# A change to a kernel

A Trainium2 kernel in Tile. Each change is traced through the code before it is run; then its result is given, and at the end why.

## The inputs

From the reference program:

~~~python
D_MODEL = 1024
BATCH = 1
SEQ = 256
DEPTH = 2
N_A_LAYERS = DEPTH // 2
N_B_LAYERS = DEPTH - N_A_LAYERS
SSM_EXPAND = 2
D_INNER = SSM_EXPAND * D_MODEL
SSM_HEAD_DIM = 64
SSM_HEADS = D_INNER // SSM_HEAD_DIM
SSM_GROUPS = 4
SSM_HEADS_PER_GROUP = SSM_HEADS // SSM_GROUPS
SSM_STATE = 128
SSM_CONV = 4
SSM_CHUNK = 128
SSM_CONV_DIM = D_INNER + 2 * SSM_GROUPS * SSM_STATE
SSM_IN_DIM = D_INNER + SSM_CONV_DIM + SSM_HEADS
ATT_HEAD_DIM = 64
ATT_HEADS = D_MODEL // (2 * ATT_HEAD_DIM)
ATT_V_DIM = 2 * ATT_HEAD_DIM
ATT_BLOCK = 128
K_DIM = ATT_HEADS * 2 * ATT_HEAD_DIM
V_TOTAL = ATT_HEADS * ATT_V_DIM
NUM_BUCKETS = 32
MAX_DISTANCE = 128
FFN_DIM = 256 * ((8 * D_MODEL // 3 + 255) // 256)
FFN_CONV = 3
EPS = 1e-6
DEPTH_2 = 1
N_HEADS = 8
HEAD_DIM = 64
N_KV_HEADS = 2
IDX_HEADS = 8
IDX_DIM = 64
TOPK_MAX = 256
Q_BLOCK = 64
N_BUCKETS = 32
D_RNN = D_MODEL
N_RNN_BLOCKS = 8
RNN_BLOCK = D_RNN // N_RNN_BLOCKS
RNN_CONV = 4
LRU_C = 8.0
D_FF = 2816
N_IN = 5448
def setup_inputs(seed=0):
    out = dict(first_inputs(seed))
    for name, value in second_inputs(seed + 1).items():
        if name != "x":
            out[name + "_2"] = value
    return out
def setup_inputs(seed=0):
    import zlib
    import numpy as np
    out = dict(_drawn_inputs(seed))
    spreads = {}
    factors = {'ssm_d': 3.976,
     'kv_ln_g': 3.937,
     'k_norm_g': 5.424,
     'attn_ln_g': 5.41,
     'q_norm_g': 5.448,
     'subln_g': 5.476,
     'ffn_ln_g': 2.894,
     'ffn_conv_b': 2.849,
     'g_mix_2': 4.929,
     'b_in_2': 6.929,
     'conv_rnn_b_2': 8.0,
     'b_rg_2': 61.268,
     'b_ig_2': 48.455,
     'g_ffn_2': 6.378,
     'conv_ffn_b_2': 33.894,
     'g_final_2': 7.986,
     'rel_bias_2': 3.173}
    for name, (base, spread) in spreads.items():
        noise = np.random.default_rng([zlib.crc32(name.encode()), seed]).standard_normal(out[name].shape)
        drawn = base * np.exp(spread * noise) if base else spread * noise
        out[name] = jnp.asarray(drawn.astype(out[name].dtype))
    for name, factor in factors.items():
        out[name] = (out[name] * factor).astype(out[name].dtype)
    return out
~~~

## The kernel

This version passes the check below. Parts that the changes do not touch are left out, as marked.

~~~python
import math
from collections import deque
from contextlib import ExitStack
import numpy as np
import concourse.bass as bass
import concourse.tile as tile
from concourse import mybir
F32 = mybir.dt.float32
F32R = mybir.dt.float32r
AF = mybir.ActivationFunctionType
ALU = mybir.AluOpType
AX = mybir.AxisListType
PSUM = bass.MemoryType.PSUM
DRAM = bass.MemoryType.DRAM
D, T, KT = 1024, 256, 8
# ... lines 16 to 18 left out
LAM_INIT = 0.8 - 0.6 * math.exp(-0.3)
NEG = -1e30
PHASES = ("mamba", "ffn0", "attn", "ffn1", "dsa", "ffn2")
CHUNK = 2048
SOLO = 3
# ... lines 24 to 32 stand in the diff
ADA_UNITS = {"ffn0": (20, 44, 0), "ffn0_out": (1, 16, 14), "attn": (5, 22, 16), "attn_out": (0, 1, 0), "ffn1": (20, 44, 8),
             "ffn1_out": (1, 16, 14), "dsa": (4, 58, 28), "dsa_out": (0, 1, 0), "ffn2": (12, 40, 16),
             "ffn2_out": (0, 1, 0)}
ADA_ORDER = list(range(8, 16)) + list(range(8)) + list(range(16, 48))
ATTN_ORDER = [("k", 0), ("q", 0), ("k", 1), ("q", 1), ("v", 0), ("v", 1), ("k", 2), ("q", 2),
# ... lines 38 to 40 left out
def _plan(phases):
    P = []
    def b8(src, c0, w=128):
        P.append((src, _rows(0, 8), [(c0, c0 + w)]))
    def down(src, nk):
        for m in range(8):
            k = 0
            while k < nk:
                n = min(8, nk - k)
                P.append((src, _rows(k, n), [(128 * m, 128 * m + 128)]))
                k += n
    def ffn(up, dn):
        for j in range(NF):
            b8(up, 128 * j)
            b8(up, FF + 128 * j)
        down(dn, NF)
    def forma(src, c0, n):
        for c in range(n):
            for h in range(2):
                P.append((src, _rows(4 * h, 4), [(c0 + 256 * c, c0 + 256 * c + 256)]))
    for ph in phases:
        if ph == "mamba":
            b8("ssm_in_w", 5120, 32)
            for t in range(8):
                b8("ssm_in_w", 4096 + 128 * t)
            for t in range(16):
                b8("ssm_in_w", 2048 + 128 * t)
            for t in range(16):
                b8("ssm_in_w", 128 * t)
            for m in range(AHEAD):
                P.append(("ssm_out_w", _rows(0, 8), [(128 * m, 128 * m + 128)]))
            for m in range(8):
                for k in range(0 if m >= AHEAD else 8, 16, 8):
                    P.append(("ssm_out_w", _rows(k, 8), [(128 * m, 128 * m + 128)]))
        elif ph == "ffn0":
            ffn("ffn_up_w0", "ffn_down_w0")
        elif ph == "ffn1":
            ffn("ffn_up_w1", "ffn_down_w1")
        elif ph == "attn":
# ... lines 80 to 82 left out
        elif ph == "dsa":
            w = "w_in_2"
            for t in range(4):
                P.append((w, _rows(0, 8), [(64 * t, 64 * t + 64), (64 * t + 256, 64 * t + 320)]))
# ... lines 87 to 94 left out
            for m in range(8):
                P.append(("w_o_attn_2", [[(64 * t, 64 * t + 64), (64 * t + 256, 64 * t + 320)] for t in range(4)],
                          [(128 * m, 128 * m + 128)]))
                P.append(("w_o_rnn_2", _rows(0, 8), [(128 * m, 128 * m + 128)]))
            down("w_out_2", 8)
        elif ph == "ffn2":
            ffn("w_up_2", "w_down_2")
    pieces = []
    for src, rows, cols in P:
        nk, nc_ = len(rows), sum(b - a for a, b in cols)
        pieces.append((src, rows, cols, nk, nc_))
    chunks = []
    for i, p in enumerate(pieces):
        n = p[3] * p[4]
        if len(chunks) < SOLO or chunks[-1]["n"] + n > CHUNK:
            off = chunks[-1]["off"] + chunks[-1]["n"] if chunks else 0
            chunks.append({"off": off, "n": 0, "p": []})
        chunks[-1]["p"].append((i, chunks[-1]["n"]))
        chunks[-1]["n"] += n
    return pieces, chunks
_PC = {}
_PN = [0]
def _param_layout():
# ... lines 118 to 131 left out
    add("g_ffn_2", 8); add("conv_ffn_w_2", 132); add("conv_ffn_b_2", 44); add("g_final_2", 8)
# ... lines 133 to 151 left out
class Net:
    NS = 5
    RB = 4
    def __init__(self, ctx, tc, a, phases, dbg=None):
# ... lines 156 to 163 left out
        P = lambda n, b, **k: ctx.enter_context(tc.tile_pool(name=n, bufs=b, **k))
        self.cp = P("const", 1)
        self.rawp = P("raw", self.RB)
        self.whp = P("wh", self.NS)
        self.wlp = P("wl", self.NS)
        self.xp = P("xn", 1)
        self.tp = P("tmp", 2)
        self.mm = P("mm", 3, space=PSUM)
        self.axp = P("ax", 5, space=PSUM)
        self.dr = P("dr", 1, space=DRAM)
        self.par = self.cp.tile([128, NPAR], F32, name="par")
        self.con = self.cp.tile([128, NCON], F32, name="con")
        self.x = self.cp.tile([128, 8, T], F32, name="x")
        self.half = self.cp.tile([128, 8], F32, name="half")
# ... lines 178 to 191 stand in the diff
        self.ns, self.nu = 0, 0
        self.bg = deque()
# ... lines 194 to 206 stand in the diff
        t = self.rawp.tile([128, CHUNK], F32, name="raw")
        self.nc.sync.dma_start(t[:, :c["n"]], bass.AP(tensor=w.tensor, offset=w.offset + 128 * c["off"],
                                                      ap=[[c["n"], 128], [1, c["n"]]]))
        self.raw[j] = t
# ... lines 211 to 214 left out
    def split(self, pool=False):
        i = self.ns
        if i >= len(self.pieces):
            return
        self.ns += 1
        nc = self.nc
        j, off = self.where[i]
        n = self.pieces[i][3] * self.pieces[i][4]
# ... lines 223 to 233 stand in the diff
        if i == self.chunks[j]["p"][-1][0]:
            del self.raw[j]
            if j + self.RB < len(self.chunks):
                self.load_chunk(j + self.RB)
    def piece(self, src):
        i = self.nu
        while self.ns <= i:
            self.split()
        self.nu += 1
        assert self.pieces[i][0] == src, (self.pieces[i], src)
        return self.spl.pop(i)
    def table(self, name):
        if name == self.tname:
            return
        self.tname = name
        p = self.nc.scalar.preload_act_table_set(name)
        for i in self.tuse:
            self.after(p, i)
        self.tload, self.tuse = p, [p]
    def after(self, later, earlier):
        self.tc.add_manual_dep(later.ins, earlier.ins.name,
                               mybir.DependencyInfo(mybir.DependencyClass.NoSync, mybir.DependencyReason.DATA),
                               reason="order of the tables")
    def act(self, out, in_, func, **k):
        i = self.nc.scalar.activation(out, in_, func, **k)
        self.after(i, self.tload)
        self.tuse.append(i)
# ... lines 261 to 265 left out
    def later(self, n, fn):
        self.q.append([n, fn])
    def step(self, bg=1):
        self.q, q = [], self.q
        for n, fn in q:
            if n <= 1:
                fn()
            else:
                self.q.append([n - 1, fn])
        for fn in self.sched.pop(self.now, ()):
            fn()
        self.now += 1
        self.since += 1
        lead = LEADS.get(self.part_of, ())
        lead = min(lead[self.since - 1] if self.since <= len(lead) else self.NS, self.cap)
        for _ in range(2):
            if self.ns < self.nu + lead:
                self.split(self.since in POOLED.get(self.part_of, ()))
        self.gate = None
        if self.adaq and self.rate is not None:
            a, b, n = ADA_UNITS[self.rate]
            if a <= self.now - self.rate_at < b:
                self.ada(n / (b - a))
        for _ in range(bg):
            if self.bg:
                self.bg.popleft()()
    def at(self, n, fn):
        assert n >= self.now
        self.sched.setdefault(n, []).append(fn)
    def rest(self):
        for n in sorted(self.sched):
            for fn in self.sched.pop(n):
                fn()
    def flush(self):
        while self.q:
            self.q, q = [], self.q
            for n, fn in q:
                if n <= 1:
                    fn()
                else:
                    self.q.append([n - 1, fn])
    def drain(self):
        while self.bg:
            self.bg.popleft()()
    def pipe(self, n, stages, first=None):
        order = list(range(len(stages)))[::-1]
        if first is not None:
            order.remove(first)
            order.insert(0, first)
        for t in range(n + len(stages) - 1):
# ... lines 316 to 319 left out
            self.bg.append(unit)
    def ps(self):
        return self.mm.tile([128, 512], F32, name="mm")
    def ax(self):
        return self.axp.tile([128, 512], F32, name="ax")
    def P(self, n, i=0, w=1):
        o, _ = _PC[n]
        return self.par[:, o + i:o + i + w]
    def mmB(self, out, src, kx, xh, xl, first, last, m=128):
        wh, wl = self.piece(src)
        n = len(kx)
        for a, k in enumerate(kx):
            h, l = wh[:, a * m:a * m + m], wl[:, a * m:a * m + m]
# ... lines 333 to 339 stand in the diff
        nc = self.nc
        nc.vector.memset(rw[:, :, :, T:T + 2].bitcast(F32), 0.0)
        nc.scalar.activation(rw[:, 0, :, T], sh, AF.Copy)
        nc.vector.tensor_tensor(rw[:, 1, :, T], sh, rw[:, 0, :, T].bitcast(F32), op=ALU.subtract)
# ... lines 344 to 362 stand in the diff
            if shift:
                c = self.tp.tile([128, 1], F32, name="rc", bufs=3)[0:m, :]
# ... lines 365 to 371 stand in the diff
        k = 0
        while k < nk:
            n = min(8, nk - k)
            self.mmB(pt, src, range(k, k + n), xh, xl, k == 0, k + n == nk, m)
            k += n
            if k >= nk:
                self.later(delay, lambda: post(pt))
            self.step(bg)
    def square(self, k, last=False):
# ... lines 381 to 394 stand in the diff
        for i, p in enumerate(parts):
            for tt in range(2):
                mm = nc.tensor.matmul(st[:, tt:tt + 1], p[:, tt * 128:tt * 128 + 128], self.ones,
                                 start=(i == 0 and tt == 0), stop=i == len(parts) - 1, skip_group_check=True)
                if behind is not None:
                    self.after(mm, behind)
        rs = self.tp.tile([128, 2], F32, name="rs")
# ... lines 402 to 413 stand in the diff
        self.nc.vector.tensor_tensor(l, y, h.bitcast(F32), op=ALU.subtract)
    def xn(self, i=0):
        h = self.xp.tile([128, 8, T], F32R, name=f"xh{i}")
        l = self.xp.tile([128, 8, T], F32R, name=f"xl{i}")
        return h, l
# ... lines 419 to 426 stand in the diff
                if self.part_of in DEFER:
                    self.at(self.now + k // DEFER[self.part_of], lambda k=k: part(k))
                else:
                    part(k)
        def part(k):
            y = self.tp.tile([128, T], F32, name="ny")
            nc.vector.scalar_tensor_tensor(y, self.x[:, k, :], g(k), self.rsb, op0=ALU.mult, op1=ALU.mult)
            if shift is None:
                self.split_act(y, h[:, k, :], l[:, k, :])
            else:
# ... lines 437 to 445 stand in the diff
        nc = self.nc
        if scale is None:
            nc.vector.tensor_tensor(self.x[:, m, :], pt, self.x[:, m, :], op=ALU.add)
        else:
# ... lines 450 to 455 stand in the diff
        if m == 7:
            self.cap = END_LEAD
    def start_dsa(self):
        nc, P = self.nc, self.P
# ... lines 460 to 462 left out
        self.act(la[:, 0], la[:, 0], AF.Exp, scale=-1.0)
# ... lines 464 to 470 left out
    def ada_in(self, stage):
        self.rate, self.rate_at = stage, self.now
    def ada_start(self, pool):
# ... lines 474 to 477 left out
        self.sc = pool.tile([128, D], F32, name="silu_c", bufs=1)
        c = self.a["c"]
        nc.sync.dma_start(self.sc, bass.AP(tensor=c.tensor, offset=c.offset, ap=[[0, 128], [1, D]]))
# ... lines 481 to 484 left out
    def ada_load(self):
        m, h = self.adal[self.adan]
        self.adan += 1
        t = self.adap.tile([128, D // 2], F32, name="ada")
        w = self.a["wada"]
        self.nc.sync.dma_start(t, bass.AP(tensor=w.tensor, offset=w.offset + (2 * m + h) * 65536,
                                          ap=[[D // 2, 128], [1, D // 2]]))
        self.adat.append(t)
    def ada(self, n):
        nc = self.nc
        self.due += n
        while self.adaq and self.due >= 1:
# ... lines 497 to 503 left out
            self.after(i, self.pace)
# ... lines 505 to 515 left out
    def mamba(self, pool, nxt):
        nc = self.nc
        P, ident = self.P, self.ident
        U = self.con[:, C_U:C_U + 128]
        SL = self.con[:, C_SL:C_SL + 128]
        rw = self.rw
        self.since, self.part_of = 0, "mamba"
        xh, xl = self.norm(lambda k: P("ssm_ln_g", k))
# ... lines 524 to 530 left out
        def post_dt(pt):
            s = tl("dtT", [32, T])
            nc.scalar.activation(s, pt, AF.Copy)
            p = self.ax()
            for c in range(2):
                nc.tensor.transpose(p[:, c * 32:c * 32 + 32], s[:, c * 128:c * 128 + 128], ident[0:32, 0:32])
            u = tl("dtu", [128, 2, 32])
            nc.vector.tensor_tensor(u, p[:, 0:64].rearrange("p (c h) -> p c h", c=2),
                                    P("dt_bias", 0, 32)[:, None, :].to_broadcast([128, 2, 32]), op=ALU.add)
# ... lines 540 to 542 left out
            self.act(e, e, AF.Exp, scale=-1.0)
# ... lines 544 to 552 left out
            nc.vector.scalar_tensor_tensor(av, dt, -1.0, ea[:, None, :].to_broadcast([128, 2, 32]),
                                           op0=ALU.mult, op1=ALU.mult)
            p = self.ax()
            nc.tensor.matmul(p[:, 0:64], U, av.rearrange("p c h -> p (c h)"), start=True, stop=True)
            nc.tensor.matmul(p[:, 64:96], SL, av[:, 0, :], start=True, stop=True)
            p2 = self.ax()
            for c in range(2):
                nc.tensor.matmul(p2[0:32, c * 128:c * 128 + 128], av[:, c, :], U, start=True, stop=True)
            nc.vector.tensor_copy(acs.rearrange("p c h -> p (c h)"), p[:, 0:96])
            nc.vector.tensor_scalar(nacs.rearrange("p c h -> p (c h)"), p[:, 0:64], -1.0, None, op0=ALU.mult)
            at = tl("acsT", [32, T])
            nc.vector.tensor_copy(at, p2[0:32, 0:T])
# ... lines 565 to 573 stand in the diff
                w = lambda k: P("ssm_conv_w", k * 24 + ct)
                nc.scalar.activation(cv, pt, AF.Identity, scale=w(3), bias=P("ssm_conv_b", ct))
                for d in range(1, 4):
                    nc.vector.scalar_tensor_tensor(cv[:, d:], pt[:, :T - d], w(3 - d), cv[:, d:],
                                                   op0=ALU.mult, op1=ALU.add)
                def act():
                    self.act(dest, cv, AF.Silu)
                    if cb is not None:
                        self.later(1, cb)
                self.later(1, act)
            return post
        def make_cb(g):
            p = self.ax()
# ... lines 587 to 589 left out
            pv = p[:, 0:384].rearrange("p (b l) -> p b l", b=3)
            nc.vector.tensor_tensor(CB[:, g, 0:2, :], pv[:, 0:3:2, :],
                                    U[:, None, :].to_broadcast([128, 2, 128]), op=ALU.mult)
            nc.scalar.activation(CB[:, g, 2, :], pv[:, 1, :], AF.Copy)
        for t in range(8):
# ... lines 595 to 601 stand in the diff
        for t in range(16):
            self.tileB("ssm_in_w", 8, xh, xl, conv_post(t, xs[:, t, :]))
        self.out("xs", xs)
        self.out("BC", BC)
# ... lines 606 to 621 left out
        def s1(t):
            a = ABC.pop(t)
# ... lines 624 to 631 left out
            p = self.ax()
            for c in range(2):
                nc.tensor.transpose(p[:, c * 128:c * 128 + 128], xs[:, t, c * 128:c * 128 + 128], ident)
            E[t] = (e, p)
        def s2(t):
            e, p = E.pop(t)
            xd = tl("xd", [128, 2, 2, 64], 3)
            nc.vector.tensor_tensor(xd, p[:, 0:256].rearrange("p (c h d) -> p c h d", c=2, h=2),
                                    dt[:, :, 2 * t:2 * t + 2].rearrange("p c (h o) -> p c h o", o=1).to_broadcast([128, 2, 2, 64]),
# ... lines 641 to 643 left out
            nc.vector.tensor_tensor(mv, e.rearrange("p b h l -> p h b l"),
                                    CB[:, t // 4, None].to_broadcast([128, 2, 3, 128]), op=ALU.mult)
            M[t], XD[t] = m, xd
        def s3(t):
            m, xd = M.pop(t), XD.pop(t)
            p = self.ax()
# ... lines 650 to 654 left out
        def s4(t):
            p = YP.pop(t)
            nc.vector.scalar_tensor_tensor(xs[:, t, :], xs[:, t, :], P("ssm_d", t), p[:, 0:256],
                                           op0=ALU.mult, op1=ALU.add)
        def zpost(t):
            def post(pt):
                z[t] = tl("z", [128, T], 10)
                self.act(z[t], pt, AF.Tanh, scale=0.5)
                nc.vector.scalar_tensor_tensor(z[t], z[t], 1.0, pt, op0=ALU.add, op1=ALU.mult)
            return post
        RS = {}
        def s5(t):
            nc.gpsimd.tensor_tensor(xs[:, t, :], xs[:, t, :], z[t], op=ALU.mult)
            nc.scalar.activation(z[t], xs[:, t, :], AF.Square)
# ... lines 669 to 671 left out
        def s6(t):
            if t % 4 < 3:
                return
            self.rstd_bc([z[t - 3], z[t]], 2048, bcast=False)
            RS[t] = self.rs
        def s7(t):
            if t % 4 < 3:
                return
            bc = self.bcast(RS[t])
            for i in range(t - 3, t + 1):
                h, l = yt(i)
                nc.vector.scalar_tensor_tensor(xs[:, i, :], xs[:, i, :], hg[:, i:i + 1], bc, op0=ALU.mult, op1=ALU.mult)
                nc.scalar.activation(h, xs[:, i, :], AF.Copy)
                (nc.gpsimd if i % 4 < 2 else nc.vector).tensor_tensor(l, xs[:, i, :], h.bitcast(F32), op=ALU.subtract)
        self.table("exp_and_others")
# ... lines 687 to 691 left out
        with self.tc.manual_schedule(engines={mybir.EngineType.PE}):
            for t in range(16):
                self.tileB("ssm_in_w", 8, xh, xl, zpost(t))
            pts = []
            for m in range(AHEAD):
                pt = (self.ps() if m < HELD else self.ax())[:, 0:T]
                pts.append(self.tileB_f("ssm_out_w", 0, 8, 16, yH, yL, pt=pt))
            self.cap = self.NS - HELD
            ws = []
            for m in range(HELD):
                ws.append(self.piece("ssm_out_w"))
# ... lines 703 to 705 left out
            self.flush()
# ... lines 707 to 712 left out
            self.cap = self.NS
            for m in range(HELD):
                self.later(1, lambda m=m: self.add_x(m, pts[m]))
            self.step()
        for m in range(HELD, 8):
            self.out_tile(m)
            post = lambda pt, m=m: self.add_x(m, pt)
            if m < AHEAD:
                self.tileB_f("ssm_out_w", 8, 16, 16, yH, yL, post, pts[m])
            else:
                self.tileB_f("ssm_out_w", 0, 16, 16, yH, yL, post)
        self.flush()
# ... lines 725 to 730 left out
    def tileB_f(self, src, k, end, nk, fh, fl, post=None, pt=None, bg=1):
        nc = self.nc
        if pt is None:
            pt = self.ps()[0:128, 0:T]
        while k < end:
            n = min(8, nk - k)
            wh, wl = self.piece(src)
            for a in range(n):
                h, l = wh[:, a * 128:a * 128 + 128], wl[:, a * 128:a * 128 + 128]
# ... lines 740 to 743 left out
            if k >= nk:
                self.later(1, lambda: post(pt))
            self.step(bg)
        return pt
    def ffn(self, pool, up, down, gs, cw, cb, gate_first, nxt, shift=None, scale=None):
        nc, P = self.nc, self.P
        rw = self.rw
        up_name = {"ffn_up_w0": "ffn0", "ffn_up_w1": "ffn1", "w_up_2": "ffn2"}[up]
        self.table("silu_and_others")
        self.ada_in(up_name)
        self.since, self.part_of = 0, "ffn"
        xh, xl = self.norm(gs, shift=shift)
# ... lines 756 to 758 left out
        def conv(j, half):
            ct = j + NF * half
            def post(pt):
                w = lambda k: P(cw, k * 44 + ct)
                c = pool.tile([128, T], F32, name=f"cv{half}", bufs=3)
                nc.scalar.activation(c, pt, AF.Identity, scale=w(2), bias=P(cb, ct))
# ... lines 765 to 768 left out
                if half == 1:
                    self.later(1, lambda: comb(j))
            return post
        def comb(j):
            g, u = (cv.pop((j, 0)), cv.pop((j, 1))) if gate_first else (cv.pop((j, 1)), cv.pop((j, 0)))
            self.act(g, g, AF.Silu)
            nc.vector.tensor_tensor(u, g, u, op=ALU.mult)
            self.later(1, lambda: self.split_act(u, hh[:, j, :], hl[:, j, :]))
        for j in range(NF):
            for half in range(2):
                if 2 * j + half < NRAW:
                    self.tileR(up, rw, shift is not None, conv(j, half))
                else:
                    self.tileB(up, 8, xh, xl, conv(j, half))
        self.flush()
        self.ada_in(up_name + "_out")
        nxt()
        for m in range(8):
            self.out_tile(m)
            self.tileB(down, NF, hh, hl, lambda pt, m=m: self.add_x(m, pt, scale and scale(m)))
        self.flush()
    def bias_scr(self, name):
# ... lines 791 to 793 left out
        def rows():
            p = self.ax()
            nc.tensor.matmul(p[0:8, 0:256], self.P(name, 0, 8)[0:32, :], self.con[0:32, C_OH:C_OH + 256],
                             start=True, stop=True)
            r = self.tp.tile([8, 384], F32, name="rev")
            nc.gpsimd.memset(r[:, 256:384], NEG)
            nc.scalar.activation(r[:, 0:256], p[0:8, 0:256], AF.Copy, scale=8.0)
# ... lines 801 to 811 left out
    def scores(self, ps, qk):
        nc = self.nc
        for a, b, n in ((0, 128, 128), (128, 384, 256)):
            for p, (q_, k_) in zip(ps, qk):
                nc.tensor.matmul(p[:, a:b], q_[:, a:a + 128], k_[:, 0:n], start=True, stop=True)
    def attn(self, pool, nxt):
        nc, P, ident = self.nc, self.P, self.ident
        tl = lambda n, s, b=1, d=F32: pool.tile(s, d, name=n, bufs=b)
        self.table("exp_and_others")
        self.ada_in("attn")
        self.since, self.part_of = 0, "attn"
# ... lines 823 to 835 left out
        rkv, rq = self.rw, self.rq
# ... lines 837 to 840 left out
        def tok(w, c):
            xh, xl = xop[w]
            src = "q_w" if w == "q" else "kv_w"
            pt = self.ps()
            ws = [self.piece(src) for _ in range(2)]
            for tt in range(2):
                s = slice(tt * 128, tt * 128 + 128)
                o = pt[:, tt * 256:tt * 256 + 256]
                for k in range(8):
                    wh, wl = ws[k // 4]
                    cs = slice(k % 4 * 256, k % 4 * 256 + 256)
                    nc.tensor.matmul(o, xh[:, k, s], wh[:, cs], start=k == 0, stop=False)
                    nc.tensor.matmul(o, xh[:, k, s], wl[:, cs], start=False, stop=False)
                    mm = nc.tensor.matmul(o, xl[:, k, s], wh[:, cs], start=False, stop=k == 7)
                if not norm:
                    self.rstd_bc([self.acc, self.sq7], D, bcast=False, behind=mm)
                    norm.append(self.rs)
                if tt == 1:
                    self.later(1, lambda: (v_post if w == "v" else qk_post)(w, c, pt))
                self.step(1)
        def v_post(w, c, pt):
            for tt in range(2):
                nc.scalar.activation(v[:, tt, c * 256:c * 256 + 256], pt[:, tt * 256:tt * 256 + 256], AF.Copy,
                                     scale=norm[0][:, tt:tt + 1])
        def qk_post(w, c, pt):
            u = tl("u" + w, [128, 2, 4, 64], 2)
            for tt in range(2):
                nc.scalar.activation(u[:, tt].rearrange("p h d -> p (h d)"), pt[:, tt * 256:tt * 256 + 256], AF.Copy,
                                     scale=norm[0][:, tt:tt + 1])
            sq = tl("usq", [128, 2, 4, 64], 1)
            nc.scalar.activation(sq.rearrange("p a h d -> p (a h d)"), u.rearrange("p a h d -> p (a h d)"), AF.Square)
            ss = tl("uss", [128, 8], 2)
            nc.vector.tensor_reduce(ss, sq.rearrange("p a h d -> p (a h) d"), axis=AX.X, op=ALU.add)
            self.rsqrt(ss, ss, 64)
            self.later(QK_LAG, lambda: qk_post2(w, c, u, ss))
        def qk_post2(w, c, u, ss):
            uf = u.rearrange("p a h d -> p (a h) d")
            nc.gpsimd.tensor_tensor(uf, uf, ss.rearrange("p (h o) -> p h o", o=1).to_broadcast([128, 8, 64]), op=ALU.mult)
# ... lines 879 to 940 left out
        def a5(h):
            p, ss = OS.pop(h)
            o = tl("o", [128, 2, 128], 2)
            nc.vector.tensor_tensor(o, p[:, 0:256].rearrange("p (a d) -> p a d", a=2),
                                    ss.rearrange("p (a o) -> p a o", o=1).to_broadcast([128, 2, 128]), op=ALU.mult)
            for qt in range(2):
                nc.tensor.transpose(p[:, 256 + qt * 128:qt * 128 + 384], o[:, qt, :], ident)
            y = self.tp.tile([128, T], F32, name="ny")
            nc.scalar.activation(y, p[:, 256:512], AF.Copy, scale=sg)
            self.split_act(y, oh[:, h, :], ol[:, h, :])
        t0 = self.now
        post = {wc: t0 + 2 * i + 2 for i, wc in enumerate(ATTN_ORDER)}
        runs, last = {}, 0
        for h in range(8):
            c = h // 2
            t = max(last + 1, max(post["k", c], post["q", c]) + QK_LAG)
            last = t
            for f in (a0, a1, a2, a3):
                runs.setdefault(t, []).append((f, h))
                t += 1
            t = max(t, post["v", c] + 1 + h % 2)
            runs.setdefault(t, []).append((a4, h))
            runs.setdefault(t + O_LAG, []).append((a5, h))
# ... lines 964 to 969 left out
        self.flush()
# ... lines 971 to 976 left out
        self.flush()
    def dsa(self, pool, nxt):
        nc, P, ident = self.nc, self.P, self.ident
# ... lines 980 to 984 left out
        rw = self.rw
        self.since, self.part_of = 0, "dsa"
        self.ada_in("dsa")
        xh, xl = self.norm(lambda k: gm[:, k:k + 1], shift=lambda k: self.mod[:, k:k + 1])
# ... lines 989 to 997 left out
        def biased(dest, bi, then=None):
            def post(pt):
                nc.scalar.activation(dest, pt, AF.Identity, bias=P("b_in_2", bi)[0:dest.shape[0], :])
                if then:
                    self.later(1, then)
            return post
        def v_tr():
            p = self.ax()
            for tt in range(2):
                nc.tensor.transpose(p[:, tt * 128:tt * 128 + 128], vT[:, tt * 128:tt * 128 + 128], ident)
            nc.scalar.activation(vt.rearrange("p a d -> p (a d)"), p[:, 0:256], AF.Copy)
        def ki_dup():
            kid = KID[0] = tl("vT", [128, T])
            nc.gpsimd.dma_start(kid[64:128, :], kw[0:64, :])
            p = self.ax()
            for tt in range(2):
                nc.tensor.transpose(p[:, tt * 8:tt * 8 + 8], kw[64:72, tt * 128:tt * 128 + 128], ident[64:72, 64:72])
            nc.vector.tensor_scalar(wi.rearrange("p a h -> p (a h)"), p[:, 0:16], 8 ** -0.5, None, op0=ALU.mult)
        for t in range(4):
            self.tileR(W, rw, True, biased(qT[:, t, :], t))
        self.tileB(W, 8, xh, xl, biased(kT, 4))
        self.tileB(W, 8, xh, xl, biased(vT, 5, v_tr))
        for t in range(4):
            self.tileB(W, 8, xh, xl, biased(qi[:, t, :], 6 + t))
        self.tileB(W, 8, xh, xl, biased(kw[0:72, :], 10, ki_dup), m=72)
# ... lines 1023 to 1026 left out
        def c0(h):
            if h % 2:
                return
            R[h], R[h + 1] = ps = [self.ax() for _ in range(2)]
            self.scores(ps, [(qi[0:64, h // 2, :], kw[0:64, :]), (qi[64:128, h // 2, :], KID[0][64:128, :])])
        def c1(h):
            p = R.pop(h)
            r = tl("at2", [128, 384], 2)
            nc.scalar.activation(r, p[:, 0:384], AF.Relu, scale=0.125)
# ... lines 1036 to 1058 left out
        def a0(i):
# ... lines 1060 to 1065 left out
            S[i], S[i + 1] = ps = [self.ax() for _ in range(2)]
            self.scores(ps, [(qT[b:b + 64, i // 2, :], kT[b:b + 64, :]) for b in (0, 64)])
        def a1(i):
            l = tl("L2", [128, 384], 2)
            nc.vector.tensor_tensor(l, S.pop(i)[:, 0:384], BI.pop(i)[:, 0, :], op=ALU.add)
# ... lines 1071 to 1079 left out
        def a2(i):
            l, sm = L.pop(i)
            nc.vector.reciprocal(sm, sm)
            p = self.ax()
            for b in range(3):
                nc.tensor.transpose(p[:, b * 128:b * 128 + 128], l[:, b * 128:b * 128 + 128], ident)
            at = tl("at2", [128, 384], 2)
            nc.scalar.activation(at, p[:, 0:384], AF.Copy)
            TT_[i] = (at, sm)
        def a3(i):
            at, sm = TT_.pop(i)
            p = self.ax()
# ... lines 1092 to 1095 left out
            nc.vector.tensor_tensor(o_sb[:, :, i // 2, i % 2, :], p[:, 0:128].rearrange("p (a d) -> p a d", a=2),
                                    sm.rearrange("p (a o) -> p a o", o=1).to_broadcast([128, 2, 64]), op=ALU.mult)
        OHL = []
        def a4(t):
# ... lines 1100 to 1102 left out
            p = self.ax()
            for qt in range(2):
                nc.tensor.transpose(p[:, qt * 128:qt * 128 + 128],
                                    o_sb[:, qt, t, :, :].rearrange("p a d -> p (a d)"), ident)
            nc.scalar.activation(oh[:, t, :], p[:, 0:256], AF.Copy)
# ... lines 1108 to 1111 left out
        gab = self.xp.tile([128, 16, T], F32, name="rw")
        ga, gb = gab[:, 0:8, :], gab[:, 8:16, :]
        yg = tl("yg", [128, 8, T])
        def xr_post(t):
            def post(pt):
# ... lines 1117 to 1123 left out
            return post
        def gates(t):
            wg = tl("wg", [128, 2, 128], 2)
            nc.gpsimd.dma_start(wg, self.a["wgates"][:, t * 256:t * 256 + 256].rearrange("p (a d) -> p a d", a=2))
            for a, (dst, bn) in enumerate(((rr, "b_rg_2"), (ii, "b_ig_2"))):
                p = self.ax()
                nc.tensor.matmul(p[:, 0:T], wg[:, a, :], xc[:, t, :], start=True, stop=True)
                self.act(dst[:, t, :], p[:, 0:T], AF.Sigmoid, bias=P(bn, t))
        def ga_post(t):
            def post(pt):
                self.act(ga[:, t, :], pt, AF.Sigmoid, bias=P("b_in_2", 27 + t))
                gates(t)
            return post
        bgb = tl("bgb", [128, 8])
        nc.vector.tensor_scalar(bgb, P("b_in_2", 35, 8), 0.5, None, op0=ALU.mult)
        def gb_post(t):
            return lambda pt: self.act(gb[:, t, :], pt, AF.Tanh, scale=0.5, bias=bgb[:, t:t + 1])
        def lru1(t):
            th = tl("xru", [128, T], 2)
            nc.vector.tensor_scalar(rr[:, t, :], rr[:, t, :], nsp(t), None, op0=ALU.mult)
            self.act(th, rr[:, t, :], AF.Tanh, scale=-1.0)
            self.act(rr[:, t, :], rr[:, t, :], AF.Exp)
            nc.scalar.activation(yg[:, t, :], rr[:, t, :], AF.Square)
            nc.vector.scalar_tensor_tensor(yg[:, t, :], yg[:, t, :], 1.0, th, op0=ALU.add, op1=ALU.mult)
        def lru2():
            self.table("sqrt_and_others")
# ... lines 1150 to 1157 left out
        self.bg.append(c2)
        for _ in range(8):
            self.bg.append(c3)
        self.bg.append(c4)
        self.bg.append(lambda: None)
        for t in range(8):
            self.tileB(W, 8, xh, xl, xr_post(t))
        self.table("sigmoid_and_others")
        for t in range(8):
            self.tileB(W, 8, xh, xl, ga_post(t))
        self.flush()
        self.table("exp_and_others")
        while len(self.bg) > 1:
            self.bg.popleft()()
        self.pipe(8, [a0, a1, a2, a3], first=1)
        for t in range(8):
            self.later(2 + t, lambda t=t: lru1(t))
        for t in range(8):
            self.tileB(W, 8, xh, xl, gb_post(t))
        self.flush()
# ... lines 1178 to 1180 left out
        self.bg.extend([lambda t=t: lru3(t) for t in range(8)])
        for t in range(4):
            self.later(1 + t, lambda t=t: a4(t))
        self.table("gelu_apprx_tanh_and_others")
        def yr_post(t):
            def post(pt):
# ... lines 1187 to 1189 left out
            return post
        for t in range(8):
            self.tileB(W, 8, xh, xl, yr_post(t), delay=2)
        self.flush()
# ... lines 1194 to 1201 left out
        for m in range(8):
            pa = self.ps()[:, 0:T]
            self.mmB(pa, "w_o_attn_2", range(4), OHL[0], OHL[1], True, True)
            self.step()
            pr = self.ps()[:, 0:T]
            self.mmB(pr, "w_o_rnn_2", range(8), rh, rl, True, True)
            def post(m=m, pa=pa, pr=pr):
# ... lines 1209 to 1213 left out
                self.later(1, lambda: self.split_act(t1, mh[:, m, :], ml[:, m, :]))
            self.later(1, post)
            self.step()
        self.flush()
        nxt()
        self.ada_in("dsa_out")
        for m in range(8):
# ... lines 1221 to 1236 stand in the diff
            for h in range(2):
                c = slice(h * 512, h * 512 + 512)
                if h:
# ... lines 1240 to 1246 stand in the diff
        mods = any(p in ph for p in ("dsa", "ffn2"))
        gains = {"mamba": "ssm_ln_g", "ffn0": "ffn_ln_g0", "ffn1": "ffn_ln_g1", "attn": "kv_ln_g"}
        def nxt_of(name):
            def f():
                i = ph.index(name) + 1 if name else 0
# ... lines 1252 to 1257 stand in the diff
                if n in gains:
                    g = lambda k: P(gains[n], k)
                else:
                    self.ada_until(16 if n == "dsa" else 40)
# ... lines 1262 to 1264 left out
                    self.shift_cols(rw, self.mod[:, a - 8:a])
                    g = lambda k: gm[:, k:k + 1]
                self.raws.append((rw[:, 0], rw[:, 1], g))
                if n == "attn":
                    self.rq = self.xn()
                    self.raws.append((*self.rq, lambda k: P("attn_ln_g", k)))
            return f
        self.mods = mods
        with ExitStack() as es:
            self.table("natural_log_exp_and_others")
            if "mamba" not in ph and mods:
# ... lines 1276 to 1280 left out
            if mods and not set(ph) & {"mamba", "ffn0", "attn", "ffn1"}:
                self.table("silu_and_others")
                self.ada_start(es.enter_context(tc.tile_pool(name="ada", bufs=2)))
                self.ada(100)
# ... lines 1285 to 1297 stand in the diff
            if "mamba" in ph:
                with tc.tile_pool(name="mamba", bufs=1) as p:
                    self.mamba(p, nxt_of("mamba"))
            self.out("x1", self.x)
            if mods and self.adaq is None:
                ap = es.enter_context(tc.tile_pool(name="ada", bufs=2))
                self.bg.extend([lambda: None] * ADA_AT + [lambda: self.ada_start(ap)])
            for n, s in (("attn", "scr1"), ("dsa", "scr2")):
                if n in ph:
                    for u in getattr(self, s)[1]:
                        self.bg.extend([u, lambda: None])
            for name, out in (("ffn0", "x2"), ("attn", "x3"), ("ffn1", "x4")):
                if name in ph:
                    with tc.tile_pool(name=name, bufs=1) as p:
                        if name == "attn":
                            self.attn(p, nxt_of(name))
                        else:
                            l = name[-1]
                            self.ffn(p, "ffn_up_w" + l, "ffn_down_w" + l, lambda k: P("ffn_ln_g" + l, k),
# ... lines 1317 to 1322 left out
            if "ffn2" in ph:
                with tc.tile_pool(name="ffn2", bufs=1) as p:
                    gf = self.gm
                    self.ffn(p, "w_up_2", "w_down_2", lambda k: gf[:, k:k + 1], "conv_ffn_w_2", "conv_ffn_b_2", False,
                             nxt_of("ffn2"), shift=lambda k: self.mod[:, 24 + k:25 + k],
                             scale=lambda m: self.mod[:, 40 + m:41 + m])
# ... lines 1329 to 1331 left out
def _pack_params(i):
# ... lines 1333 to 1358 left out
    o, _ = _PC["b_in_2"]
# ... lines 1360 to 1373 left out
    put("g_final_2", _col(i["g_final_2"]))
    return t
def _sources(i):
    g = lambda n: np.asarray(i[n])
    return {"ssm_in_w": g("ssm_in_w")[0], "ssm_out_w": g("ssm_out_w")[0], "kv_w": g("kv_w"), "q_w": g("q_w")[0],
# ... lines 1379 to 1382 left out
def _pack_weights(i, phases):
    src = _sources(i)
# ... lines 1385 to 1387 left out
    for c in chunks:
        buf = w[128 * c["off"]:128 * (c["off"] + c["n"])].reshape(128, c["n"])
        for pi, off in c["p"]:
            s, rows, cols, nk, ncol = pieces[pi]
            a = src[s]
# ... lines 1393 to 1402 left out
def host_arrays(i, phases=PHASES):
    x = np.asarray(i["x"])[0]
    a = {
        "xT": np.ascontiguousarray(x.reshape(T, 8, 128).transpose(2, 1, 0)).reshape(128, 8 * T),
# ... lines 1407 to 1415 left out
def kernel(**inputs):
# ... lines 1417 to 1423 left out
    args["out"] = nc.dram_tensor("out_0_dram", (T, D), F32, kind="ExternalOutput").ap()
# ... lines 1425 to 1427 left out
    return r.results[0]["out_0_dram"].reshape(1, T, D)
~~~

## The check

Each version is built for the chip and then run in the instruction-level simulator with its race detector on. The run must end, and the outputs must be finite and agree with the reference within bounds. A version can fail by a data race, a semaphore race, a deadlock, NaN or inf, wrong values, a read of memory that it has not written, or a refusal by the build. The simulator fills memory that was never written with NaN and refuses most reads of bytes that still belong to an earlier tile. Tile gives a tile its slot at its first write; tiles of one tag take their slots in the order in which the code first writes them, while other ready work may be reordered; a deadlock over slots is found when the kernel is built.

## Change 1, to the kernel above

~~~diff
--- before.py
+++ after.py
@@ -24,9 +24,10 @@
 PAR_AT = 6
 NRAW = 4
 AHEAD, HELD = 5, 3
-DEFER = {"mamba": 2, "ffn": 8}
+DEFER = {"mamba": 3, "ffn": 8}
 LEADS = {"attn": [4] * 24, "dsa": [3] * 6, "ffn": [4, 3, 3, 2, 2, 2, 2, 3, 3, 3, 4, 4, 4, 4]}
-POOLED = {"mamba": (1, 3, 5)}
+POOLED = {"mamba": ()}
+WARM = 20
 END_LEAD = 3
 QK_LAG, O_LAG = 3, 3
 ADA_AT = 8
@@ -178,14 +179,12 @@
         nc.vector.memset(self.half, -0.5)
         self.tuse, self.tname = [], None
         self.since, self.part_of = 0, None
-        self.pre = None
+        self.pre, self.last_mm = [], None
+        self.first = []
         self.onec = self.cp.tile([128, 1], F32, name="onec")
         nc.vector.memset(self.onec, 1.0)
         e = _PC["kv_ln_g"][0]
         nc.scalar.dma_start(self.par[:, 0:e], a["par"][:, 0:e])
-        xv = a["xT"].rearrange("p (k t) -> p k t", k=8)
-        for h in range(4):
-            nc.sync.dma_start(self.x[:, 2 * h:2 * h + 2, :], xv[:, 2 * h:2 * h + 2, :])
         self.ident = self.con[:, C_ID:C_ID + 128]
         self.ones = self.onec
         self.raw, self.spl = {}, {}
@@ -194,13 +193,26 @@
         self.q = []
         self.sched = {}
         self.adaq, self.rate = None, None
+        self.fin = None
         self.cap, self.gate = self.NS, None
         self.now = 0
+        xv = a["xT"].rearrange("p (k t) -> p k t", k=8)
+        self.warm()
+        nc.sync.dma_start(self.x[:, 0:2, :], xv[:, 0:2, :])
         for j in range(min(self.RB, len(self.chunks))):
             self.load_chunk(j)
             if j == 0:
+                for h in range(1, 4):
+                    nc.sync.dma_start(self.x[:, 2 * h:2 * h + 2, :], xv[:, 2 * h:2 * h + 2, :])
                 nc.sync.dma_start(self.con[:, 0:C_OH], a["con"][:, 0:C_OH])
         self.raws = []
+    def warm(self):
+        nc = self.nc
+        z = self.tp.tile([128, T], F32R, name="sq")
+        nc.vector.memset(z.bitcast(F32), 0.0)
+        p = self.ax()
+        for _ in range(WARM):
+            nc.tensor.matmul(p[:, 0:T], z[:, 0:128], z, start=True, stop=True)
     def load_chunk(self, j):
         c = self.chunks[j]
         w = self.a["w"]
@@ -223,11 +235,16 @@
         src = self.raw[j][:, off:off + n]
         wh = self.whp.tile([128, 1024], F32R, name="wh")
         wl = self.wlp.tile([128, 1024], F32R, name="wl")
-        nc.scalar.activation(wh[:, :n], src, AF.Copy)
+        up = nc.scalar.activation(wh[:, :n], src, AF.Copy)
+        self.first = self.first or [up]
+        if i == 1:
+            self.second = up
         if pool:
             nc.gpsimd.tensor_tensor(wl[:, :n], src, wh[:, :n].bitcast(F32), op=ALU.subtract)
         else:
             self.pace = nc.vector.tensor_tensor(wl[:, :n], src, wh[:, :n].bitcast(F32), op=ALU.subtract)
+            if len(self.first) == 1:
+                self.first.append(self.pace)
             if self.gate is not None:
                 self.after(self.pace, self.gate)
         self.spl[i] = (wh, wl)
@@ -333,7 +350,7 @@
             nc = self.nc
             nc.tensor.matmul(out, h, xh[:, k, :], start=first and a == 0, stop=False)
             nc.tensor.matmul(out, h, xl[:, k, :], start=False, stop=False)
-            nc.tensor.matmul(out, l, xh[:, k, :], start=False, stop=last and a == n - 1)
+            self.last_mm = nc.tensor.matmul(out, l, xh[:, k, :], start=False, stop=last and a == n - 1)
     def raw_tile(self):
         return self.xp.tile([128, 2, 8, T + 2], F32R, name="rw")
     def shift_cols(self, rw, sh):
@@ -344,19 +361,22 @@
     def mkraw(self, k):
         nc = self.nc
         for h, l, g in self.raws:
-            nc.scalar.activation(h[:, k, 0:T], self.x[:, k, :], AF.Copy, scale=g(k))
+            a = nc.scalar.activation(h[:, k, 0:T], self.x[:, k, :], AF.Copy, scale=g(k))
+            if not self.now and k > 1:
+                self.after(a, self.first[0])
             i = nc.vector.scalar_tensor_tensor(l[:, k, 0:T], self.x[:, k, :], g(k), h[:, k, 0:T].bitcast(F32),
                                                op0=ALU.mult, op1=ALU.subtract)
             if k == 7 and self.now:
                 self.gate = i
-    def tileR(self, src, rw, shift, post, m=128, bg=1):
+            if not self.now and k > 1:
+                self.after(i, self.first[1])
+    def tileR(self, src, rw, shift, post, m=128, bg=1, lag=1, pt=None):
         nc = self.nc
         n = T + 2 if shift else T
-        pt = self.ps()[0:m, 0:n]
+        pt = (self.ps() if pt is None else pt)[0:m, 0:n]
         self.mmB(pt, src, range(8), rw[:, 0, :, 0:n], rw[:, 1, :, 0:n], True, True, m)
-        if self.pre:
-            self.pre()
-            self.pre = None
+        if self.pre and lag < 3:
+            self.pre.pop(0)()
         def f():
             u = self.tp.tile([128, T], F32, name="ru", bufs=3)[0:m, :]
             nc.vector.tensor_tensor(u, pt[:, 0:T], self.rsb[0:m, :], op=ALU.mult)
@@ -365,7 +385,7 @@
                 nc.scalar.activation(c, pt[:, T:T + 1], AF.Copy)
                 nc.scalar.activation(u, u, AF.Identity, bias=c)
             post(u)
-        self.later(1, f)
+        self.later(lag, f)
         self.step(bg)
     def tileB(self, src, nk, xh, xl, post, m=128, bg=1, delay=1):
         pt = self.ps()[0:m, 0:T]
@@ -381,14 +401,18 @@
         nc = self.nc
         if k == 0:
             self.acc = self.tp.tile([128, T], F32, name="sqacc", bufs=1)
-            nc.scalar.activation(self.acc, self.x[:, 0, :], AF.Square)
+            i = nc.scalar.activation(self.acc, self.x[:, 0, :], AF.Square)
+        else:
+            s = self.tp.tile([128, T], F32, name="sq")
+            i = nc.scalar.activation(s, self.x[:, k, :], AF.Square)
+        if not self.now:
+            self.after(i, self.second)
+        if k == 0:
             return
-        s = self.tp.tile([128, T], F32, name="sq")
-        nc.scalar.activation(s, self.x[:, k, :], AF.Square)
         if k == 7:
             self.sq7 = s
         else:
-            nc.gpsimd.tensor_tensor(self.acc, self.acc, s, op=ALU.add)
+            (nc.gpsimd if self.now else nc.vector).tensor_tensor(self.acc, self.acc, s, op=ALU.add)
     def rstd_bc(self, parts, n, bcast=True, behind=None):
         nc = self.nc
         st = self.ax()
@@ -402,12 +426,14 @@
         self.rsqrt(rs, st[:, 0:2], n)
         self.rs = rs
         return self.bcast(rs) if bcast else None
-    def bcast(self, rs):
+    def bcast(self, rs, behind=None):
         nc = self.nc
         bc = self.ax()
         for tt in range(2):
-            nc.tensor.matmul(bc[:, tt * 128:tt * 128 + 128], rs[:, tt:tt + 1].to_broadcast([128, 128]),
-                             self.ident, start=True, stop=True)
+            mm = nc.tensor.matmul(bc[:, tt * 128:tt * 128 + 128], rs[:, tt:tt + 1].to_broadcast([128, 128]),
+                                  self.ident, start=True, stop=True)
+            if behind is not None:
+                self.after(mm, behind)
         return bc[:, 0:T]
     def split_act(self, y, h, l):
         self.nc.scalar.activation(h, y, AF.Copy)
@@ -419,8 +445,10 @@
     def norm(self, g, shift=None):
         nc = self.nc
         h, l = self.xn()
+        def sums():
+            self.rstd_bc([self.acc, self.sq7], D, bcast=False, behind=self.last_mm if apart else None)
         def start():
-            bc = self.rstd_bc([self.acc, self.sq7], D)
+            bc = self.bcast(self.rs, self.last_mm if apart else None)
             self.rsb = self.tp.tile([128, T], F32, name="rsb", bufs=1)
             nc.scalar.activation(self.rsb, bc, AF.Copy)
             for k in range(8):
@@ -437,9 +465,13 @@
                 nc.scalar.activation(h[:, k, :], y, AF.Identity, bias=shift(k))
                 nc.vector.scalar_tensor_tensor(l[:, k, :], y, shift(k), h[:, k, :].bitcast(F32),
                                                op0=ALU.add, op1=ALU.subtract)
-        if self.part_of in DEFER:
-            self.pre = start
+        apart = self.part_of == "mamba"
+        if apart:
+            self.pre = [sums, start]
+        elif self.part_of in DEFER:
+            self.pre = [lambda: (sums(), start())]
         else:
+            sums()
             start()
         return h, l
     def add_x(self, m, pt, scale=None):
@@ -450,6 +482,8 @@
             nc.vector.scalar_tensor_tensor(self.x[:, m, :], pt, scale, self.x[:, m, :], op0=ALU.mult, op1=ALU.add)
         self.square(m)
         self.mkraw(m)
+        if self.fin is not None:
+            self.later(1, lambda: self.final_k(m))
         if m == 7:
             self.cap = self.NS
     def out_tile(self, m):
@@ -565,9 +599,8 @@
             nc.gpsimd.dma_start(scr.rearrange("c h l -> h c l"), at.rearrange("h (c l) -> h c l", c=2))
             self.out("dt", dt)
             self.out("acs", acs)
-        self.tileR("ssm_in_w", rw, False, post_dt, m=32)
-        self.flush()
-        self.table("silu_and_others")
+            self.table("silu_and_others")
+        self.tileR("ssm_in_w", rw, False, post_dt, m=32, lag=3, pt=self.ax())
         def conv_post(ct, dest, cb=None):
             def post(pt):
                 cv = self.tp.tile([128, T], F32, name="cv", bufs=3)
@@ -595,7 +628,7 @@
             cb = (lambda g=t - 4: make_cb(g)) if t >= 4 else None
             post = conv_post(16 + t, BC[:, t, :], cb)
             if t < NRAW:
-                self.tileR("ssm_in_w", rw, False, post)
+                self.tileR("ssm_in_w", rw, False, post, lag=2 if t == 0 else 1)
             else:
                 self.tileB("ssm_in_w", 8, xh, xl, post)
         xs = self.xp.tile([128, 16, T], F32, name="rw")
@@ -1221,16 +1254,17 @@
             self.out_tile(m)
             self.tileB("w_out_2", 8, mh, ml, lambda pt, m=m: self.add_x(m, pt, self.mod[:, 16 + m:17 + m]))
         self.flush()
+    def final_k(self, k):
+        nc = self.nc
+        dg = self.tp.tile([128, 128], F32, name="ny")
+        nc.vector.tensor_scalar(dg, self.ident, self.P("g_final_2", k), None, op0=ALU.mult)
+        for tt in range(2):
+            nc.tensor.matmul(self.fin[tt][k // 4][:, k % 4 * 128:k % 4 * 128 + 128],
+                             self.x[:, k, tt * 128:tt * 128 + 128], dg, start=True, stop=True)
     def final(self):
-        nc, P = self.nc, self.P
+        nc = self.nc
         o = self.a["out"].rearrange("(a p) d -> p a d", p=128)
-        pt = [[self.ax() for _ in range(2)] for _ in range(2)]
-        for k in range(8):
-            dg = self.tp.tile([128, 128], F32, name="ny")
-            nc.vector.tensor_scalar(dg, self.ident, P("g_final_2", k), None, op0=ALU.mult)
-            for tt in range(2):
-                nc.tensor.matmul(pt[tt][k // 4][:, k % 4 * 128:k % 4 * 128 + 128], self.x[:, k, tt * 128:tt * 128 + 128],
-                                 dg, start=True, stop=True)
+        pt = self.fin
         self.rstd_bc([self.acc, self.sq7], D, bcast=False)
         y = self.xp.tile([128, 2, D], F32, name="rw")
         for tt in range(2):
@@ -1240,7 +1274,7 @@
                     nc.scalar.activation(y[:, tt, c], pt[tt][h], AF.Copy, scale=self.rs[:, tt:tt + 1])
                 else:
                     nc.vector.tensor_scalar(y[:, tt, c], pt[tt][h], self.rs[:, tt:tt + 1], None, op0=ALU.mult)
-                nc.sync.dma_start(o[:, tt, c], y[:, tt, c])
+                (nc.scalar if h else nc.sync).dma_start(o[:, tt, c], y[:, tt, c])
     def run(self):
         tc, nc, P = self.tc, self.nc, self.P
         ph = self.phases
@@ -1252,6 +1286,7 @@
                 self.raws = []
                 if i == len(ph):
                     self.ada_until(48)
+                    self.fin = [[self.ax() for _ in range(2)] for _ in range(2)]
                     return
                 n = ph[i]
                 rw = self.rw = self.raw_tile()
@@ -1285,13 +1320,12 @@
             nxt_of(None)()
             for k in range(8):
                 self.mkraw(k)
-                if k == 3:
+                if k == 1:
                     self.split()
-            self.split()
             self.split()
             for k in range(8):
                 self.square(k)
-            for _ in range(self.NS - 3):
+            for _ in range(self.NS - 2):
                 self.split()
             if "mamba" in ph and mods:
                 self.start_dsa()
~~~

### Trace

1. The diff, hunk by hunk.
 - Constants: `DEFER["mamba"]` 2 to 3, `POOLED["mamba"]` emptied, `WARM = 20` new.
 - `__init__`: `pre` becomes a list; `last_mm`, `first`, `fin` added; x DMAs reordered on the sync queue; `warm()` uses tag `sq` and one `ax` bank.
 - `split`: records `first` (two instructions) and `second`.
 - `mmB`: records `last_mm`.
 - `mkraw`: order edges while `now` is 0.
 - `tileR`: `lag` and `pt` arguments, `pre.pop(0)`.
 - `square`: an edge to `second`; the sum on VectorE while `now` is 0.
 - `bcast`/`norm`: `sums` split from `start`, with `behind` edges.
 - `add_x`, `final_k`, `final`, `nxt_of`: final products made during the last down projection, in four `ax` banks; half of the output DMAs on scalar.
 - `mamba`: dt tile in an `ax` bank with lag 3, flush removed, silu table moved into `post_dt`; conv tile 0 has lag 2.
 - `run`: split order.

2. `warm`. `z` is [128, 256] F32R under tag `sq`, the same bytes as the F32 `sq` tiles, so tp does not grow. `nc.vector.memset(z.bitcast(F32), 0.0)` writes all of it before the 20 matmuls read it. `shift_cols` likewise memsets columns T and T+1 of an F32R tile through a bitcast, and column T+1 reaches a matmul unrewritten, so the builder takes that producer. `p[:, 0:T]` is 1 KiB of a bank, inside the one-bank limit of the Trainium skill's PSUM page. Every matmul is `start=True, stop=True`, nobody reads `p`, and both slots are released after the last matmul. `self.tp` and `self.axp` exist by then. Closed.

3. Start of `run`, counted by hand. `mkraw(0)` and `mkraw(1)` take no edge (`k > 1` is false). Then `if k == 1: self.split()` handles piece 0: `self.first = self.first or [up]`, then `self.first.append(self.pace)` because `pool` is False. `mkraw(2)` reads `first[0]` and `first[1]`; both exist. The next `split()` is piece 1 and sets `self.second` before the square loop. Splits total 1 + 1 + (5 - 2) = 5 = NS; the old count was 1 + 2 + 2 = 5.

4. Can those edges close a cycle? `first[0]` waits only for chunk 0, whose DMA is issued after x[0:2]; the other x DMAs follow it without waiting for compute. `second` waits for chunk 1, one of the RB = 4 chunks issued at once into four raw slots. Nothing feeding either instruction depends on `mkraw(k > 1)` or on a square. Each edge joins instructions of one engine: scalar to scalar, vector to vector. No cycle.

5. `square` at `now` = 0: VectorE adds `s` into `acc`, and Tile tracks both operands. Tag `sq` has 2 slots; `z` is gone after the warm matmuls, each `s` after its add, and s7 stays as `sq7` until `rstd_bc`. One slot is always left to recycle. Closed.

6. Does any delayed post run before `rsb` exists? `later` is followed by `step`, which runs entries with n <= 1 and decrements the rest.
 - dt tile, now 0: lag 3, so `if self.pre and lag < 3` is false; its entry goes 3 to 2.
 - conv 0, now 1: `pre.pop(0)` is `sums`; `last_mm` is this tile's last matmul. Entries: dt 2 to 1, conv 0 2 to 1.
 - conv 1, now 2: pops `start`, which assigns `self.rsb`; the step then runs dt, conv 0 and conv 1 in that order.
 `f` reads `self.rsb` at call time, after the assignment. `start` reads `self.rs`, set by `sums` with no other `rstd_bc` between.

7. Is `xh/xl` complete when first used? `self.at(self.now + k // DEFER[...])` with now = 2 and divisor 3: k 0..2 at 2, k 3..5 at 3, k 6..7 at 4. `at` accepts n = now. Conv 2's step is now 3 and conv 3's is now 4. Conv 4 (NRAW = 4) is the first `tileB`, after that step. All eight slices are written by then in code order. The old divisor 2 would have put k = 6 at now 5, one tile late, so the change to 3 is needed and sufficient.

8. PSUM slots there. The mm pool has 3: conv 0 and conv 1 wait together, conv 2 takes the third, and the first two are read in conv 1's step. The ax pool has 5: the dt tile, `st`, `bc`, then `p` and `p2` of `post_dt`. `st` is freed by `rsqrt`, `bc` by the copy to `rsb`, the dt tile by `f`'s multiply. No holder waits for a later tile of the tag.

9. SBUF slots of the burst. `ru` has 3 buffers and three `u` tiles arise in one step, each consumed by its own post. `cv` has 3: conv 0 and 1 leave two, whose Silu calls come first in the next step's queue, ahead of conv 2's `cv`. Every reader precedes the recycling first write. Closed.

10. Removed flush and moved table. Inside `post_dt` the Exp is emitted first and `self.table("silu_and_others")` comes last, with edges from everything in `tuse`. Conv 0's post comes after it in the queue, and its Silu goes through `self.act` one step later, after `tload`. Between the dt tile and that load the printed code issues Copy, besides that Exp; the Trainium skill's ScalarE page says cheap functions such as copy and identity are in every set. `dt`, `acs` and the scratch DMA are emitted at conv 1, while their printed users `s1`..`s3` are after the xs tiles. Lines 544 to 552 are not printed; the visible body writes straight through.

11. `behind` edges: `mm` and `last_mm` are both PE instructions, and `last_mm` was emitted earlier, so the edge points forward. `apart` is assigned before any closure runs. For ffn, `pre` holds one lambda calling both; its first `tileR` has lag 1 and pops it. For dsa `sums()` and `start()` run at once.

12. The final stage. `ffn` calls `nxt()` after a flush and before the down loop, so `fin` exists before `add_x(0)`. `raws` is empty there, so `mkraw` does nothing. `add_x(m)` updates `x[:, m, :]`, then `self.later(1, lambda: self.final_k(m))`, where `m` is a parameter, so the binding is right. The down loop has 8 tiles; `add_x(7)` queues `final_k(7)`, and `flush` loops `while self.q`, running it before `final`.

13. Banks there: four `fin` tiles held, plus one ax left for `st` in `final`: 5 of 5. First writes go fin[0][0], fin[1][0] at k = 0 and fin[0][1], fin[1][1] at k = 4, and `st` last. `ada_until(48)` ends before the tiles are made, and the down loop allocates only from `mm`. `bcast=False` asks for no second tile. No slot deadlock.

14. Values there. Each product is a single `start=True, stop=True` matmul on its own 128 columns; a later start clears bits in the bank but, by the same PSUM page, not data. Each `fin` bank gets 4 × 128 = 512 columns, so the whole-bank read finds all of them written. ScalarE and VectorE read different banks by `h`. `dg` is a narrower `ny` tile with its own write each time.

15. Output DMAs: h = 0 on sync, h = 1 on scalar, into disjoint columns and from disjoint slices of `y`; both are legal issuing engines. `POOLED["mamba"] = ()` only sends the subtract to VectorE, and `since in ()` is valid.

16. Weighing. The riskiest accesses are the delayed `f` reading `rsb`, closed by `start` being popped in conv 1's `tileR` before its step, and conv 4's read of `xh`, closed by the divisor 3. The bank count in the final stage fits exactly at 5. No fault was found; residual risk lies in left-out lines. The forecast is that the version passes.

Verdict before the run: it passes the check (chance of passing: 88 in 100).

### Result

The version passed the check. It also gave the right result on a Trainium2 chip.

## Why change 1 passed

A near version read memory that it had not written, or went out of bounds:

~~~text
RuntimeError: Attempt to read data for sbuf tensor xh0_210 (id: 39) accessed memory that's uninitialized
~~~

From that version to this one:

~~~diff
--- before.py
+++ after.py
@@ -25,5 +25,5 @@
 NRAW = 4
 AHEAD, HELD = 5, 3
-DEFER = {"mamba": 2, "ffn": 8}
+DEFER = {"mamba": 3, "ffn": 8}
 LEADS = {"attn": [4] * 24, "dsa": [3] * 6, "ffn": [4, 3, 3, 2, 2, 2, 2, 3, 3, 3, 4, 4, 4, 4]}
 POOLED = {"mamba": ()}
~~~

The place that could break is the handover from raw tiles to normalised ones. `start` is now popped in the `tileR` of conv tile 1, with `now` = 2, and `self.at(self.now + k // DEFER[self.part_of], ...)` spreads the eight `part(k)` over later steps. Tiles 0 to 3 read the raw operand (`NRAW = 4`). Conv tile 4, at `now` = 5, is the first `tileB`, and its matmuls on all eight slices of `xh` and `xl` are emitted before its own `step` runs the functions due at 5.

With `"mamba": 3` the parts fall at 2 (k 0 to 2), 3 (k 3 to 5) and 4 (k 6 and 7), so all are emitted before those matmuls. With `"mamba": 2`, the near version, k 6 and 7 fall at 5 and are written after tile 4 has read them. Its message names `xh0_210` as uninitialized; the reader is likely the matmul on slice 6 of tile 4.

The starting kernel also had 2, but there `pre` was popped in the dt tile at `now` = 0, so the last parts ran at 3.

The deciding rule, that Tile can order a read only behind a write already emitted, is inferred from the code and the message. The simulator pass alone says nothing about the chip; the reported chip run was right.

The trace in hindsight. Step 7 decided it: it computed the dates of the parts for divisor 3 and named slice 6 as one that 2 would leave late. The near version's message agrees, though it names the tile and not the slice.

Step 8 is false in one count: "then `p` and `p2` of `post_dt`" gives two ax tiles. The printed `post_dt` makes three: `p` for the transposes, a second `p`, and `p2`. Its "No holder waits for a later tile of the tag" is also false for the ax tag: the dt tile is held until `f`'s multiply, which reads `rsb`, and `rsb` is made through the later ax tiles `st` and `bc`. Its finding stands, since the run met no slot deadlock.

Step 10 rested partly on left-out lines of `post_dt`, and steps 6 and 8 on the left-out `rsqrt`; the pass settles those doubts for this build, as it does the exact fit of five ax banks in step 13.

To carry over. When a change moves the start of deferred writes to a later step, recompute the step of the last write against the step whose code first reads the whole tile, counting that the read is emitted before that step's deferred calls.
